# A change to a kernel

A Trainium2 kernel in Tile. Each change is traced through the code before it is run; then its result is given, and at the end why.

## The inputs

From the reference program:

~~~python
D_MODEL = 1024
BATCH = 1
SEQ = 512
DEPTH = 2
GRID_W = 64
CTX_LEN = 256
EPS = 1e-6
F_MIN = 1e-6
A_HEAD_DIM = 128
A_HEADS = D_MODEL // (2 * A_HEAD_DIM)
A_WIDTH = A_HEADS * A_HEAD_DIM
HGRN_CHUNK = 64
B_GROUPS = 4
B_WIDTH = D_MODEL - A_WIDTH
B_GROUP_DIM = B_WIDTH // B_GROUPS
B_CHUNK = 128
EV_IN = 5 * A_WIDTH + 2 * B_WIDTH
C_WIDTH = D_MODEL // 4
C_GROUPS = 4
C_GROUP_DIM = C_WIDTH // C_GROUPS
MLA_V_DIM = 128
MLA_HEADS = (D_MODEL - C_WIDTH) // MLA_V_DIM
MLA_NOPE = 128
MLA_ROPE = 64
MLA_QK = MLA_NOPE + MLA_ROPE
Q_LORA = 384
KV_LORA = 256
OD_IN = C_WIDTH + Q_LORA + KV_LORA + MLA_ROPE
ROPE_THETA = 10000.0
ATTN_BLOCK = 128
D_FF = 2816
CONV_W = 3
kernel_name = 'hybrid_flow_backbone'
~~~

The reference program's inputs, by name, type and shape:

~~~text
x: float32 [1, 512, 1024]
c: float32 [1, 1024]
ctx: float32 [1, 256, 1024]
c_ctx: float32 [1024]
ada_w: float32 [2, 1024, 6144]
ada_b: float32 [2, 6144]
norm_mix_w: float32 [2, 1024]
norm_ffn_w: float32 [2, 1024]
ev_w_in: float32 [1, 1024, 3584]
ev_lb_logits: float32 [1, 2, 512]
ev_onorm_w: float32 [1, 128]
ev_vnorm_w: float32 [1, 4, 128]
ev_ws: float32 [1, 4, 128, 128]
ev_bs: float32 [1, 4, 128]
ev_w_out: float32 [1, 1024, 1024]
od_w_in: float32 [1, 1024, 960]
od_qa_norm_w: float32 [1, 384]
od_w_qb: float32 [1, 384, 1152]
od_kva_norm_w: float32 [1, 256]
od_w_kvb: float32 [1, 256, 1536]
od_q_norm_w: float32 [1, 192]
od_k_norm_w: float32 [1, 192]
od_w_out: float32 [1, 1024, 1024]
ffn_w_up: float32 [2, 1024, 5632]
ffn_conv_w: float32 [2, 3, 2816]
ffn_conv_b: float32 [2, 2816]
ffn_w_down: float32 [2, 2816, 1024]
~~~

## The kernel

This version passes the check below. Parts that the changes do not touch are left out, as marked.

~~~python
import math
from collections import deque
from contextlib import ExitStack
import numpy as np
import concourse.bass as bass
import concourse.tile as tile
from concourse import mybir
from concourse._compat import with_exitstack
F32 = mybir.dt.float32
F32R = mybir.dt.float32r
I32 = mybir.dt.int32
U8 = mybir.dt.uint8
AF = mybir.ActivationFunctionType
ALU = mybir.AluOpType
AX = mybir.AxisListType
PSUM = bass.MemoryType.PSUM
P = 128
D = 1024
KD = D // P
NL = 512
NCX = 256
NT = NL + NCX
EPS = 1e-6
F_MIN = 1e-6
D_FF = 2816
NFF = D_FF // P
NH_A = 4
NH = 6
NFQ = 258
SEGS = ((NCX, NL), (0, NCX))
FF_GROUPS = ((3, 3, 3, 3, 3, 3, 4), (2, 4, 4, 4, 4, 4))
FF_PLAIN = (2, 3)
PROD_ON_V = ((2,), (0, 1, 2, 3))
PROD_OWN = ((6,), (0, 4, 5, 6))
PROD_UNITS = ((0,), (1, 2, 3), (4,), (5,), (6,))
PROD_USE = (0, 1, 2, 3, 4, 5, 6)
PROD_FIRST = (0, 1, 2, 3, 4, 5, 6)
def _ff_per(layer, g):
    return 8 // FF_GROUPS[layer][g]
def prod_order(layer, t):
    return PROD_FIRST if t == FF_PLAIN[layer] else PROD_USE
# ... lines 42 to 88 left out
def _ffn_chunks(layer):
    o = []
    groups, starts, seq = _ff_order(layer)
    for kind, i, *cs in seq:
        if kind == "up":
            o.append((f"up{layer}", i))
            o.append((f"up{layer}", NFF + i))
        else:
            for r in range(2 if i == len(groups) - 1 and layer == 0 else 1):
                o += [(f"down{layer}_{i}", c) for c in cs[0]]
    return o
def _ktile(w, c0, n):
    k = w.shape[0] // P
    return w[:, c0:c0 + n].reshape(k, P, n).transpose(1, 0, 2).reshape(P, k * n)
# ... lines 103 to 153 left out
CHUNK_F = {"ev_in": 1024, "ev_v": 1024, "ev_vp": 1024, "ev_out": 1024, "od_out": 1024, "up0": 1024,
# ... lines 155 to 159 left out
VEC = {}
# ... lines 161 to 166 left out
NVEC = _n
def cols(a):
    a = np.asarray(a).reshape(-1, P)
    return a.T
# ... lines 171 to 187 left out
NMSK = 5 * 32 + P
# ... lines 189 to 204 left out
NCST = P + 1
# ... lines 206 to 236 left out
def chunk_offsets():
    off = {}
    n = 0
    for key in chunk_order():
        if key not in off:
            off[key] = n
            n += P * CHUNK_F[key[0]]
    return off
class _Stream:
    def __init__(self, nc, w, raw_pool, hl_pool, order, offs, split, last_pool, sums):
# ... lines 247 to 252 left out
        while i < len(order):
            kind, t = order[i]
            if kind[:2] == "up" and FF_PLAIN[int(kind[2:])] <= t < NFF:
                for u in PROD_UNITS:
                    self.units.append((i, u))
# ... lines 258 to 265 left out
    def raw_own(self, key):
        return key[0] == "up1" and key[1] >= NFF + FF_PLAIN[1]
    def load(self, n):
        while self.n_dma < len(self.order):
# ... lines 270 to 277 left out
            else:
                t = self.raw_pool.tile([P, f], F32, tag="raw", name="raw")
# ... lines 280 to 283 left out
    def prep(self):
# ... lines 285 to 287 left out
        if u is None:
# ... lines 289 to 291 left out
            h = self.hl_pool.tile([P, f], F32R, tag="w", name="wh")
            l = self.hl_pool.tile([P, f], F32R, tag="w", name="wl")
# ... lines 294 to 297 left out
        else:
# ... lines 299 to 302 left out
            for j in u:
# ... lines 304 to 308 left out
                else:
                    w_ = self.hl_pool.tile([P, 1024], F32R, tag="w", name="wp")
# ... lines 311 to 318 left out
    def products(self, layer, u, g, v, ts):
        V, S, G = self.nc.vector, self.nc.scalar, self.nc.gpsimd
# ... lines 321 to 336 left out
    def ready(self):
        if self.n_unit == len(self.units):
            return False
        i, u = self.units[self.n_unit]
        used = sum(self.live.values())
        if u is None:
            return used <= 4 if any(len(k) == 3 for k in self.live) else len(self.live) < 2
        own = PROD_OWN[int(self.order[i][0][2:])]
        return used + len([j for j in u if j not in own]) <= 6 and not self.own & set(u)
    def next(self, key):
        assert self.items[self.pos] == key, (self.items[self.pos], key)
        if self.pos:
            k = self.items[self.pos - 1]
            self.live.pop(k)
            self.own -= set(k[2:])
        while key not in self.hl:
            self.prep()
        while self.ready():
            self.prep()
        self.pos += 1
        self.load(2 if self.part is None else 3)
        return self.hl.pop(key)
@with_exitstack
def backbone(ctx: ExitStack, tc, w, xt, ada, vec, cst, msk, rop, wst, bs, pew, out):
    nc = tc.nc
    V, S, G, T = nc.vector, nc.scalar, nc.gpsimd, nc.tensor
    cp = ctx.enter_context(tc.tile_pool(name="const", bufs=1))
    sm = ctx.enter_context(tc.tile_pool(name="small", bufs=4))
    wraw = ctx.enter_context(tc.tile_pool(name="wraw", bufs=3))
    whl = ctx.enter_context(tc.tile_pool(name="whl", bufs=6))
    tp = ctx.enter_context(tc.tile_pool(name="tmp", bufs=3))
    pp = ctx.enter_context(tc.tile_pool(name="psum", bufs=1, space=PSUM))
    def bank(tag):
        tag = "mm" if tag == "mm" else "aux"
        return pp.tile([P, 512], F32, tag=tag, name=tag, bufs=4)
    vt = cp.tile([P, NVEC], F32, name="vt")
    ct = cp.tile([P, NCST], F32, name="ct")
# ... lines 374 to 377 left out
    def vcol(name, j=0, n=1):
        o, wd = VEC[name]
        return vt[:, o + j:o + j + n]
    mods = [cp.tile([P, 48, 2], F32, name=f"mods{l}") for l in range(2)]
    xlp = ctx.enter_context(tc.tile_pool(name="xlp", bufs=1))
    lb = cp.tile([P, 8], F32, name="lb")
    omlb = cp.tile([P, 8], F32, name="omlb")
    sc_pad = cp.tile([P, KD, 32], F32, name="sc_pad")
    def rsqrt(v, y, n):
        with tc.high_priority(200):
            t = sm.tile([P, n], F32, tag=f"rst{n}", name="rst", bufs=1 if n > 64 else 2)
            yi, vi = y.bitcast(I32), v.bitcast(I32)
            V.tensor_scalar(yi, vi, 1, None, op0=ALU.logical_shift_right)
            V.tensor_scalar(yi, yi, -1, 0x5F3759DF, op0=ALU.mult, op1=ALU.add)
            for _ in range(3):
                V.tensor_tensor(t[:], v, y, op=ALU.mult)
                V.scalar_tensor_tensor(t[:], t[:], -0.5, y, op0=ALU.mult, op1=ALU.mult)
                V.scalar_tensor_tensor(y, t[:], 1.5, y, op0=ALU.add, op1=ALU.mult)
# ... lines 396 to 407 left out
    def split(kind, raw, h, l):
        S.copy(h, raw)
        e = G if kind in on_pool else V
        e.tensor_tensor(l, raw, h.bitcast(F32), op=ALU.subtract)
    on_pool = {"dft_c", "ev_v", "qb_a", "qb_b", "kvb_k", "kvb_v", "od_out", "ev_out", "dft_t", "down0_3", "od_f", "od_q", "od_kv", "ev_in", "ev_vp", "up0", "up1"}
    on_pool |= {f"down{l}_{g}" for l in range(2) for g in range(len(FF_GROUPS[l]) - 1)} | {"down1_3"}
    ws = _Stream(nc, w, wraw, whl, chunk_order(), chunk_offsets(), split, lambda l, dt=F32R: last_pool[l](dt),
                 lambda l, n: sum_pool[l](n))
    def mm3(ps, a, b, first, last):
        T.matmul(ps, a[0], b[0], start=first, stop=False)
        T.matmul(ps, a[0], b[1], start=False, stop=False)
        T.matmul(ps, a[1], b[0], start=False, stop=last)
    bg = {"gla": deque(), "ada": deque(), "sum": deque()}
    def advance(kind):
        q = bg[kind]
        while q:
            try:
                next(q[0])
                return True
            except StopIteration:
                q.popleft()
        return False
    def drain(kind):
        while advance(kind):
            pass
    n_tick = [0]
    def tick():
        n_tick[0] += 1
        advance("gla")
        if n_tick[0] % 2:
            advance("ada")
    l0 = ExitStack()
    ap_ = l0.enter_context(tc.tile_pool(name="adap", bufs=3))
    sp = l0.enter_context(tc.tile_pool(name="slots", bufs=10))
    lx = ExitStack()
    xcp = lx.enter_context(tc.tile_pool(name="xcp", bufs=1, side="right"))
    spx = lx.enter_context(tc.tile_pool(name="slotsx", bufs=8, side="right"))
    l0c = l0.enter_context(tc.tile_pool(name="l0c", bufs=1))
    mk = l0c.tile([P, NMSK], U8, name="mk")
    wstt = l0c.tile([P, 512], F32, tag="sum0", name="wstt")
    bsb = l0c.tile([P, 512], F32, tag="sum1", name="bsb")
    ada_raw = {}
    ada_seq = [(l, g, k, hf if l or g else 1 - hf) for l in range(2) for g in range(3) for k in range(KD)
               for hf in range(2)]
    ada_n = [0]
    def ada_load(upto):
        while ada_n[0] < min(upto, len(ada_seq)):
            i = ada_n[0]
            if i < 8:
                t = spx.tile([P, 1024], F32, tag="X", name="ada_t")
            elif i < 13:
                t = sp.tile([P, 1024], F32, tag="S", name="ada_t")
            else:
                t = ada_late(i) if i >= 64 else ap_.tile([P, 1024], F32, tag="ada", name="ada_t")
            nc.sync.dma_start(t[:], ada[ada_seq[i]])
            ada_raw[i] = t
            ada_n[0] += 1
    def ada_group(l, g, rest):
        base = (l * 3 + g) * 16
        ps = bank("ad")
        for k in range(KD):
            for hf in range(2):
                i = base + 2 * k + hf
                ada_load(i + 1)
                t = ada_raw.pop(i)
                for j in range(2):
                    q = 2 * hf + j
                    T.matmul(ps[32 * q:32 * q + 32, :], sc_pad[:, k, :], t[:, j * 512:(j + 1) * 512],
                             start=(k == 0), stop=(k == KD - 1))
            ada_load(min(base + 2 * k + 5, 64 if base < 64 else 96))
            for _ in range(rest):
                yield
        asb = tp.tile([P, 512], F32, tag="t2k", name="asb")
        S.copy(asb[:], ps[:])
        pt = bank("ad")
        for b in range(4):
            T.transpose(pt[:, b * P:(b + 1) * P], asb[:, b * P:(b + 1) * P], ident)
        o = mods[l][:, g * 16:(g + 1) * 16, :].rearrange("p (j b) c -> p b j c", b=4)
        i0 = pt[:].rearrange("p (b j r) -> p b j r", b=4, r=32)[:, :, :, 0:2]
        i1 = vcol("ada_b", l * 48 + g * 16, 16).rearrange("p (j b) -> p b j", b=4).unsqueeze(3)
        for b in range(4):
            V.tensor_tensor(o[:, b], i0[:, b], i1[:, b].to_broadcast([P, 4, 2]), op=ALU.add)
        yield
    class Norm:
        def __init__(self, x, n):
            self.x, self.n = x, n
            self.acc = tp.tile([P, n], F32, tag=f"acc{n}", name="acc", bufs=1)
        def add(self, k):
            x = self.x(k)
            if k == 0:
                S.activation(self.acc[:], x, AF.Square)
                return
            t = tp.tile([P, self.n], F32, tag="t2k", name="sq")
            S.activation(t[:], x, AF.Square)
            V.tensor_tensor(self.acc[:], self.acc[:], t[:], op=ALU.add)
        def stats(self, *more):
            ps = bank("sc")
            rows = []
            for m in (self,) + more:
                m.row = len(rows)
                rows += [m.acc[:, r * P:(r + 1) * P] for r in range(m.n // P)]
            n = len(rows)
            for r, a in enumerate(rows):
                T.matmul(ps[:, r:r + 1], a, ones, start=True, stop=True)
            v = tp.tile([P, n], F32, tag="nv", name="nv", bufs=1)
            self.y = tp.tile([P, n], F32, tag=f"ny{self.n}", name="ny", bufs=1)
            V.tensor_scalar(v[:], ps[:, 0:n], 1.0 / D, EPS, op0=ALU.mult, op1=ALU.add)
            rsqrt(v[:], self.y[:], n)
            for m in more:
                m.y = self.y
        def spread(self):
            self.r = bank("sc")
            for r in range(self.n // P):
                T.matmul(self.r[:, r * P:(r + 1) * P], self.y[:, self.row + r:self.row + r + 1].to_broadcast([P, P]),
                         ident,
                         start=True, stop=True)
        def modulate(self, k, w1, sh, dst):
            n = self.n
            t = tp.tile([P, n], F32, tag="t2k", name="mt")
            V.scalar_tensor_tensor(t[:], self.x(k), w1, self.r[:, 0:n], op0=ALU.mult, op1=ALU.mult)
            S.activation(dst[0], t[:], AF.Identity, bias=sh)
            V.scalar_tensor_tensor(dst[1], t[:], sh, dst[0].bitcast(F32), op0=ALU.add, op1=ALU.subtract)
    def scale_vec(name, l, which, dst):
        sc = mods[l][:, which * 8:which * 8 + 8, :]
        nw = vcol(name, l * 8, 8).unsqueeze(2).to_broadcast([P, 8, 2])
        V.scalar_tensor_tensor(dst, sc, 1.0, nw, op0=ALU.add, op1=ALU.mult)
    def xseg(s):
        return (lambda k: xl[:, k, :]) if s == 0 else (lambda k: xc[:, k, :])
    def load_x():
        xl = xlp.tile([P, KD, NL], F32, tag="xl", name="xl")
        xc = xcp.tile([P, KD, NCX], F32, tag="xc", name="xc")
        for h in range(2):
            k = slice(4 * h, 4 * h + 4)
            nc.sync.dma_start(xl[:, k, :], xt[k, :, NCX:NT].rearrange("k p t -> p k t"))
        nc.sync.dma_start(xc[:], xt[:, :, 0:NCX].rearrange("k p t -> p k t"))
        return xl, xc
    x0 = [sp.tile([P, 2, NT], F32, tag="S", name="x0") for _ in range(KD // 2)]
    for k in range(KD):
        (nc.sync if k % 2 == 0 else nc.scalar).dma_start(x0[k // 2][:, k % 2, :], xt[k])
    ada_load(2)
    ws.load(1)
    ada_load(6)
    ws.load(3)
    ada_load(16)
    def x0seg(s):
        a, n = SEGS[s]
        return lambda k: x0[k // 2][:, k % 2, a:a + n]
    warm = bank("sc")
    for _ in range(36):
        T.matmul(warm[:, 0:P], ident, ident, start=True, stop=True)
    norms = [Norm(x0seg(s), SEGS[s][1]) for s in range(2)]
    for k in range(KD):
        for s in (1, 0):
            norms[s].add(k)
    w1 = cp.tile([P, 4, 8, 2], F32, name="w1")
    def xslot(dt=F32R):
        return sp.tile([P, 2, NT], dt, tag="S", name="slot")
    def xtile():
        return spx.tile([P, 2, NT], F32R, tag="X", name="xt")
    def sl(t, s):
        a, n = SEGS[s]
        return (t[:, 0, a:a + n], t[:, 1, a:a + n])
    quart = sm.tile([P, 2], F32, tag="quart", name="quart", bufs=1)
    V.tensor_tensor(quart[:], ident[:, 0:2], ident[:, 32:34], op=ALU.add)
    for q in (2, 3):
        V.tensor_tensor(quart[:], quart[:], ident[:, 32 * q:32 * q + 2], op=ALU.add)
    def first_mods(j):
        ps = bank("ad")
        for hf in (1, 0):
            t = ada_raw.pop(2 * j + 1 - hf)
            for k in range(KD):
                q = 32 * (k % 4)
                T.matmul(ps[q:q + 32, hf * P:(hf + 1) * P], sc_pad[:, k, :], t[:, k * P:(k + 1) * P],
                         start=k < 4, stop=k >= 4)
        a = tp.tile([P, 2, P], F32, tag="t2k", name="fm")
        S.copy(a[:].rearrange("p a b -> p (a b)"), ps[:, 0:2 * P])
        yield
        for hf in (1, 0):
            o = ps[:, 2 * P + 2 * hf:2 * P + 2 * hf + 2]
            T.matmul(o, a[:, hf, :], quart[:], start=True, stop=True)
            V.tensor_scalar(mods[0][:, 8 * hf + j, :], o, vcol("ada_b", 8 * hf + j), None, op0=ALU.add)
        V.scalar_tensor_tensor(w1[:, 0, j, :], mods[0][:, 8 + j, :], 1.0, vcol("nmix", j).to_broadcast([P, 2]),
                               op0=ALU.add, op1=ALU.mult)
        yield
    def first_x(j):
        x = xtile()
        for s in (1, 0):
            norms[s].modulate(j, w1[:, 0, j, s:s + 1], mods[0][:, j, s:s + 1], sl(x, s))
        X.append(x)
    AH = 2
    X = []
    pv = [bank("mm") for _ in range(4)] + [bank("sc") for _ in range(2)]
    rall = sp.tile([P, NT], F32, tag="S", name="rall")
    with tc.manual_schedule(engines={mybir.EngineType.PE}):
        norms[0].stats(norms[1])
        ahead = [first_mods(j) for j in range(KD)]
        next(ahead[0])
        next(ahead[0])
        for s in (1, 0):
            a, n = SEGS[s]
            norms[s].spread()
            V.tensor_copy(rall[:, a:a + n], norms[s].r[:, 0:n])
            norms[s].r = rall[:, a:a + n]
        first_x(0)
        next(ahead[1])
        next(ahead[1])
        for kk in range(4):
            wh, wl = ws.next(("ev_v", kk))
            for j in range(2):
                k = 2 * kk + j
                if k + 1 < KD:
                    first_x(k + 1)
                for c in range(6):
                    if c in (2, 4) and k + AH < KD:
                        next(ahead[k + AH])
                    a = (X[k][:, 0, c * P:(c + 1) * P], X[k][:, 1, c * P:(c + 1) * P])
                    mm3(pv[c][:], a, (wh[:, j * 512:(j + 1) * 512], wl[:, j * 512:(j + 1) * 512]),
                        k == 0, k == KD - 1)
    vv = [sp.tile([P, 3, 512], F32, tag="S", name="vv") for _ in range(2)]
    for l, g in ((0, 1), (0, 2), (1, 0)):
        bg["ada"].append(ada_group(l, g, 3))
    for c in range(6):
        S.copy(vv[c // 3][:, c % 3, :], pv[c][:])
    mk0 = sp.tile([P, NMSK], F32, tag="S", name="mk0")
    nc.scalar.dma_start(mk0[:], msk)
    G.tensor_copy(mk[:], mk0[:])
    nc.scalar.dma_start(wstt[:], wst)
    nc.scalar.dma_start(bsb[:], bs.to_broadcast([P, 512]))
    vtile = lambda c, h: vv[c // 3][:, c % 3, h * P:(h + 1) * P]
    def proj(key, src):
        wh, wl = ws.next(key)
        ps = (bank("mm"), bank("mm"))
        for k in range(KD):
            a = (wh[:, k * P:(k + 1) * P], wl[:, k * P:(k + 1) * P])
            for s in range(2):
                mm3(ps[s][:, 0:SEGS[s][1]], a, sl(src[k], s), k == 0, k == KD - 1)
            tick()
        return ps
    def gla(h, QG, FF, Y):
        q, sg = QG[:, 0, :], QG[:, 1, :]
        QQ, KK, SC = qk[:, 0:2, :], qk[:, 2:4, :], scr[:]
        def pick(a, off, dims):
            return bass.AP(a.tensor, a.offset + off, [list(a.ap[0])] + dims)
        V.tensor_scalar(KK, FF[:], -1.0, 1.0, op0=ALU.mult, op1=ALU.add)
        G.tensor_tensor(SC[:, 1, :], KK[:, 0, :], KK[:, 1, :], op=ALU.add)
        V.tensor_tensor(QQ[:, 0, :], q, FF[:, 1, :], op=ALU.mult)
        V.tensor_tensor(QQ[:, 1, :], q, FF[:, 0, :], op=ALU.mult)
        yield
        yield
        near = tp.tile([P, 6, 32], F32, tag="nv", name="near", bufs=1)
        def blocks(rhs):
            ps = bank("sc")
            for c in range(6):
                for u in range(4):
                    a = c * P + 32 * u
                    T.matmul(ps[32 * u:32 * u + 32, c * 32:c * 32 + 32], SC[:, 1, a:a + 32], rhs(a),
                             start=True, stop=True)
            return ps[:, 0:192].rearrange("p (c t) -> p c t", c=6)
        S.copy(near[:], blocks(lambda a: q[:, a:a + 32]))
        def merge_k(m):
            S.copy(SC[:, 1, :].rearrange("p (b h m) -> p b h m", h=2, m=m),
                   pick(KK, 0, [[2 * m, NT // (2 * m)], [NT + m, 2], [1, m]]))
        merge_k(1)
        yield
        yield
        for lv in range(7):
            m = 1 << lv
            nb = NT // (2 * m)
            dd = [[2 * m, nb], [NT + m, 2], [1, m]]
            if lv < 5:
                dims = [[2 * m, 16 // m], [NT + m, 2], [1, m]]
                ps = blocks(lambda a: pick(QQ, a, dims))
                V.copy_predicated(near[:], mk[:, 32 * lv:32 * lv + 32].unsqueeze(1).to_broadcast([P, 6, 32]), ps)
            else:
                dims = [[2 * m, P // (2 * m)], [NT + m, 2], [1, m]]
                for s, (a0, n) in enumerate(SEGS):
                    ps = bank("sc")
                    nj = n // P
                    for j in range(nj):
                        T.matmul(ps[:, j * P:(j + 1) * P], SC[:, 1, a0 + j * P:a0 + (j + 1) * P],
                                 pick(QQ, a0 + j * P, dims), start=True, stop=True)
                    if lv == 5:
                        S.copy(SC[:, 0, a0:a0 + n], ps[:, 0:n])
                    else:
                        V.copy_predicated(SC[:, 0, a0:a0 + n].rearrange("p (c t) -> p c t", c=nj),
                                          mk[:, 160:160 + P].unsqueeze(1).to_broadcast([P, nj, P]),
                                          ps[:, 0:n].rearrange("p (c t) -> p c t", c=nj))
                if lv == 5:
                    for u in range(4):
                        r = slice(32 * u, 32 * u + 32)
                        S.copy(SC[r, 0, :].rearrange("p (c t) -> p c t", c=6)[:, :, r], near[r])
            qa = pick(QQ, 0, dd)
            V.tensor_tensor(qa, qa, pick(FF[:], NT + m, [[2 * m, nb], [-(NT + m), 2], [0, m]]), op=ALU.mult)
            ka = pick(KK, 0, dd)
            V.tensor_tensor(ka, ka, pick(FF[:], m, [[2 * m, nb], [NT - m, 2], [0, m]]), op=ALU.mult)
            ta = pick(FF[:], 0, [[NT, 2], [2 * m, nb]])
            V.tensor_tensor(ta, ta, pick(FF[:], m, [[NT, 2], [2 * m, nb]]), op=ALU.mult)
            if lv < 6:
                merge_k(2 * m)
            yield
            yield
        tot = sm.tile([P, 2, 6], F32, tag="tot", name="tot")
        V.tensor_copy(tot[:], pick(FF[:], 0, [[NT, 2], [P, 6]]))
        seqs = ((0, 1, 2, 3, 4, 5), (1, 0, 5, 4, 3, 2))
        items = [(d, i, seqs[d][i]) for d in range(2) for i in range(5)]
        KT = FF[:].rearrange("p a b -> p (a b)")
        for g0 in range(0, 10, 4):
            grp = items[g0:g0 + 4]
            ps = bank("st")
            for j, (d, i, c) in enumerate(grp):
                T.transpose(ps[:, j * P:(j + 1) * P], KK[:, d, c * P:(c + 1) * P], ident)
            S.copy(KT[:, g0 * P:(g0 + len(grp)) * P], ps[:, 0:len(grp) * P])
            yield
        st = KK.rearrange("p a b -> p (a b)")
        for g0 in range(0, 10, 4):
            grp = items[g0:g0 + 4]
            ps = bank("st")
            for j, (d, i, c) in enumerate(grp):
                T.matmul(ps[:, j * P:(j + 1) * P], KT[:, (g0 + j) * P:(g0 + j + 1) * P], vtile(c, h),
                         start=True, stop=True)
            for j, (d, i, c) in enumerate(grp):
                e = g0 + j
                if i == 0:
                    V.tensor_copy(st[:, e * P:(e + 1) * P], ps[:, j * P:(j + 1) * P])
                else:
                    V.scalar_tensor_tensor(st[:, e * P:(e + 1) * P], st[:, (e - 1) * P:e * P], tot[:, d, c:c + 1],
                                           ps[:, j * P:(j + 1) * P], op0=ALU.mult, op1=ALU.add)
            yield
        ss = sm.tile([P, 6], F32, tag="ss", name="ss")
        rr = sm.tile([P, 6], F32, tag="rr", name="rr")
        po = []
        for s, (a0, n) in enumerate(SEGS):
            ps = bank("sc")
            for j in range(n // P):
                c = a0 // P + j
                o = ps[:, j * P:(j + 1) * P]
                more = [(d, seqs[d].index(c)) for d in range(2) if seqs[d].index(c) > 0]
                T.matmul(o, SC[:, 0, c * P:(c + 1) * P], vtile(c, h), start=True, stop=not more)
                for x, (d, i) in enumerate(more):
                    e = d * 5 + i - 1
                    T.matmul(o, QQ[:, 1 - d, c * P:(c + 1) * P], st[:, e * P:(e + 1) * P],
                             start=False, stop=x == len(more) - 1)
            for j in range(n // P):
                c = a0 // P + j
                junk = tp.tile([P, P], F32, tag="t2k", name="junk")
                S.activation(junk[:], ps[:, j * P:(j + 1) * P], AF.Square, accum_out=ss[:, c:c + 1])
            po.append(ps)
            yield
        V.tensor_scalar(ss[:], ss[:], 1.0 / P, EPS, op0=ALU.mult, op1=ALU.add)
        rsqrt(ss[:], rr[:], 6)
        for s, (a0, n) in enumerate(SEGS):
            nj = n // P
            V.tensor_tensor(SC[:, 1, a0:a0 + n].rearrange("p (c t) -> p c t", c=nj),
                            po[s][:, 0:n].rearrange("p (c t) -> p c t", c=nj),
                            rr[:, a0 // P:a0 // P + nj].unsqueeze(2).to_broadcast([P, nj, P]), op=ALU.mult)
        yield
        Y[h] = xslot()
        for s, (a0, n) in enumerate(SEGS):
            ps = bank("sc")
            for j in range(n // P):
                c = a0 + j * P
                T.transpose(ps[:, j * P:(j + 1) * P], SC[:, 1, c:c + P], ident)
            V.scalar_tensor_tensor(q[:, a0:a0 + n], ps[:, 0:n], vcol("onorm"), sg[:, a0:a0 + n],
                                   op0=ALU.mult, op1=ALU.mult)
            yh, yl = sl(Y[h], s)
            S.copy(yh, q[:, a0:a0 + n])
            G.tensor_tensor(yl, q[:, a0:a0 + n], yh.bitcast(F32), op=ALU.subtract)
        yield
    Y = [None] * KD
    qk = xlp.tile([P, 4, NT], F32, tag="xl", name="qk")
    scr = xcp.tile([P, 2, NT], F32, tag="xc", name="scr")
    for h in range(NH_A):
        QG = xslot(F32)
        FF = xslot(F32)
        for part in (0, 2, 3, 4):
            ps = proj(("ev_in", part * 4 + h), X)
            for s, (a0, n) in enumerate(SEGS):
                p_ = ps[s][:, 0:n]
                if part in (0, 4):
                    d = QG[:, 0 if part == 0 else 1, a0:a0 + n]
                    S.activation(d, p_, AF.Sigmoid)
                    V.tensor_tensor(d, p_, d, op=ALU.mult)
                else:
                    dr = part - 2
                    d = FF[:, dr, a0:a0 + n]
                    S.activation(d, p_, AF.Sigmoid)
                    j = dr * 4 + h
                    V.tensor_scalar(d, d, omlb[:, j:j + 1], lb[:, j:j + 1], op0=ALU.mult, op1=ALU.add)
                    V.tensor_scalar(d, d, F_MIN, None, op0=ALU.max)
        drain("gla")
        bg["gla"].append(gla(h, QG, FF, Y))
    vp = [sp.tile([P, 3, 512], F32, tag="S", name="vp") for _ in range(2)]
    ms = sm.tile([P, 24], F32, tag="ms", name="ms")
    mr = sm.tile([P, 24], F32, tag="mr", name="mr")
    for r in range(2):
        pv = [bank("mm") for _ in range(3)]
        for kk in range(4):
            wh, wl = ws.next(("ev_vp", kk))
            for c in range(3):
                for j in range(2):
                    k = 2 * kk + j
                    t0 = (3 * r + c) * P
                    a = (X[k][:, 0, t0:t0 + P], X[k][:, 1, t0:t0 + P])
                    mm3(pv[c][:], a, (wh[:, j * 512:(j + 1) * 512], wl[:, j * 512:(j + 1) * 512]),
                        k == 0, k == KD - 1)
                tick()
        for c in range(3):
            S.activation(vp[r][:, c, :], pv[c][:], AF.Gelu_apprx_tanh)
            t = tp.tile([P, 512], F32, tag="t2k", name="vsq")
            S.activation(t[:], vp[r][:, c, :], AF.Square)
            e = (3 * r + c) * 4
            V.tensor_reduce(ms[:, e:e + 4], t[:].rearrange("p (g d) -> p g d", g=4), axis=AX.X, op=ALU.add)
    V.tensor_scalar(ms[:], ms[:], 1.0 / P, EPS, op0=ALU.mult, op1=ALU.add)
    rsqrt(ms[:], mr[:], 24)
# ... lines 822 to 825 left out
    for g in range(4):
        ps = proj(("ev_in", 20 + g), X)
        U = xcp.tile([P, 2, NT], F32, tag="xc", name="U")
# ... lines 829 to 849 left out
    def residual(xs, ps, gate):
        V.scalar_tensor_tensor(xs, ps, gate, xs, op0=ALU.mult, op1=ALU.add)
    def residual(xs, ps, gate):
        V.scalar_tensor_tensor(xs, ps, gate, xs, op0=ALU.mult, op1=ALU.add)
    def out_pass(key, nk, src, dst, gcol, each, chunks=None):
        per = 8 // nk
        for m in range(KD):
            if chunks is not None and m // per not in chunks:
                continue
            if m % per == 0:
                wh, wl = ws.next((key, m // per))
            d = dst(m)
            ps = [bank("mm") for _ in d]
# ... lines 863 to 872 left out
    def mod_hook(nrm, w1c, shc, dst, extra):
        def each(m):
            if m == 0:
                nrm.stats()
            extra(m)
            if m == 2:
                nrm.spread()
            if m >= 2:
                for k in range(8 * (m - 2) // 6, 8 * (m - 1) // 6):
                    nrm.modulate(k, w1c(k), shc(k), dst(k))
        return each
    def ffn(layer, X, src, parts, late, down_last):
# ... lines 885 to 889 left out
        def up(t, first):
            ch = [ws.next((f"up{layer}", t))]
            if first:
                ch.append(ws.next((f"up{layer}", NFF + t)))
            ps = [[bank("mm") for _ in range(nbanks)] for _ in range(1)]
            def mms(i, s, k0=0, k1=KD):
                c0, b, bc, n = parts[s]
                wh, wl = ch[i]
                for k in range(k0, k1):
                    mm3(ps[i][b][:, bc:bc + n], (wh[:, k * P:(k + 1) * P], wl[:, k * P:(k + 1) * P]), src(X[k], s),
                        k == 0, k == KD - 1)
# ... lines 901 to 913 left out
            else:
                for i in range(2):
                    if i:
                        ch.append(ws.next((f"up{layer}", NFF + t)))
                        ps.append([bank("mm") for _ in range(nbanks)])
                    for k in range(KD):
# ... lines 920 to 930 left out
        def whole(x):
            return (x[:, 0, 0:nw], x[:, 1, 0:nw])
# ... lines 933 to 935 left out
        def tv(i, kk):
            if layer and i < 2:
                return X[4 * i + kk][:, :, nw:nw + nh]
            t = tt[(0 if layer else 2 * i) + kk // 2][:].rearrange("p a b -> p (a b)")[:, 0:4 * nh]
            return t.rearrange("p (k s n) -> p k s n", k=2, s=2)[:, kk % 2]
# ... lines 941 to 958 left out
        def replace(t4):
            for kk in range(4):
                x = X[kk]
                S.copy(x[:, 0, n2], t4[:, kk, :])
                G.tensor_tensor(x[:, 1, n2], t4[:, kk, :], x[:, 0, n2].bitcast(F32), op=ALU.subtract)
        def xq(k0, n):
            return [(X[k0 + kk][:, 0, n], X[k0 + kk][:, 1, n]) for kk in range(4)]
        def up_products(t, gate):
            ts = [[(tv(i, kk)[:, 0, :], tv(i, kk)[:, 1, :]) for kk in range(4)] for i in range(3)]
            rhs = [xq(0, n1), ts[1], xq(4, n2), ts[0], ts[2], xq(4, n1), xq(0, n2)]
            def product(j, ps):
                h, l = ws.next((f"up{layer}", t, j))
                for kk in range(4):
                    mm3(ps[:, 0:nh], (h[:, kk * P:(kk + 1) * P], l[:, kk * P:(kk + 1) * P]), rhs[j][kk],
                        kk == 0, kk == 3)
                return ps[:, 0:nh]
            def add(o, a, b):
                V.tensor_tensor(o, a, b, op=ALU.add)
            b1, b2, b4, b3 = bank("mm"), bank("mm"), bank("aux"), bank("aux")
            u = tp.tile([P, nh], F32, tag="t2k", name="u")
            w_ = tp.tile([P, nh], F32, tag="t2k", name="w")
# ... lines 980 to 993 left out
        for kind, i, *cs in seq:
            if kind == "up" and i >= plain:
                gate = t1tile()
                u, w_ = up_products(i, gate)
# ... lines 998 to 1055 left out
        def late():
            nr[1].spread()
            for k in range(KD):
                nr[1].modulate(k, w1[:, w1i, k, 1:2], mods[shl][:, shi + k, 1:2], sl(Xn[k], 1))
        return Xn, (nr[1].stats, late)
    X, late = two_pass("ev_out", KD, Y4, 0, 16, 1, "nffn", 4, 0, 24, xtile, False)
    t1tile = lambda: ap_.tile([P, NT], F32, tag="ada", name="t1")
    ttile = xslot
    def sums0(n):
        if n == 1:
            return [tp.tile([P, 512], F32, tag="t2k", name="sum")[:]]
        return [l0c.tile([P, 512], F32, tag=f"sum{i}", name="sum")[:] for i in range(2)] + \
            [tp.tile([P, 512], F32, tag="acc512", name="sum", bufs=1)[:]]
    sum_pool[0] = sums0
    last_pool[0] = lambda dt: ap_.tile([P, 1024], dt, tag="ada", name="wp")
# ... lines 1071 to 1073 left out
    def down_last0(key, n, pairs):
        drain("ada")
        res["X"], res["late"] = two_pass(key, n, pairs, 0, 40, 2, "nmix", 1, 1, 0, xtile, True)
# ... lines 1077 to 1079 left out
    lp = ctx.enter_context(tc.tile_pool(name="l1", bufs=17))
    l1p = ctx.enter_context(tc.tile_pool(name="l1p", bufs=4))
    def lt(dt=F32R):
        return lp.tile([P, 2, NL], dt, tag="L", name="lt")
    def hl_out(h, l, ps):
        S.copy(h, ps)
        V.tensor_tensor(l, ps, h.bitcast(F32), op=ALU.subtract)
    def hl_scaled(h, l, ps, wcol):
        S.activation(h, ps, AF.Copy, scale=wcol)
        V.scalar_tensor_tensor(l, ps, wcol, h.bitcast(F32), op0=ALU.mult, op1=ALU.subtract)
    def sumsq(ps, acc):
        junk = tp.tile([P, 384], F32, tag="t2k", name="junk")
        S.activation(junk[:, 0:ps.shape[-1]], ps, AF.Square, accum_out=acc)
    def rstd(ssq, n, scale):
        r = sm.tile([P, n], F32, tag="rsd", name="rsd")
        if isinstance(scale, float):
            V.tensor_scalar(ssq, ssq, scale, EPS, op0=ALU.mult, op1=ALU.add)
        rsqrt(ssq, r[:], n)
        return r
    def rope(dst, src, heads):
# ... lines 1100 to 1102 left out
        tmp = tp.tile([P, 2, n, 2, 16], F32, tag="t2k", name="rope")
# ... lines 1104 to 1112 left out
    def tok_proj(name, n, tiles, banks, between):
        for kk in range(4):
            if kk in between:
                between[kk]()
            wh, wl = ws.next((name, kk))
            for c, b in zip(tiles, banks):
                for j in range(2):
                    k = 2 * kk + j
                    a = (X[k][:, 0, c * P:(c + 1) * P], X[k][:, 1, c * P:(c + 1) * P])
                    mm3(b[:, 0:n], a, (wh[:, j * n:(j + 1) * n], wl[:, j * n:(j + 1) * n]), k == 0, k == KD - 1)
    pf = [bank("mm") for _ in range(4)]
    tok_proj("od_f", 256, range(2, 6), pf, {2: late[0]})
    XF = [lt() for _ in range(2)]
# ... lines 1126 to 1131 left out
    ks = sm.tile([P, 12], F32, tag="ks", name="ks")
# ... lines 1133 to 1144 left out
    def kv_pair(k, lat):
        if lat:
            return kvl[k][:, 0, :], kvl[k][:, 1, :]
        t = kvl[2][:, k, :]
        return t[:, 0:NCX], t[:, NCX:2 * NCX]
    def turn_kv(k):
        for s, (a0, n) in enumerate(SEGS):
            ps = bank("sc")
            for j in range(n // P):
                c = a0 // P + j
                t = kvr[c][:, k * P:(k + 1) * P] if k < 2 else kp2[:, c].rearrange("p g d -> p (g d)")
                T.transpose(ps[:, j * P:(j + 1) * P], t, ident)
            if k < 2:
                h, l = kv_pair(k, s == 0)
                hl_scaled(h, l, ps[:, 0:n], vcol("kva", k))
            else:
                hl_out(kpe[:, 0, a0:a0 + n], kpe[:, 1, a0:a0 + n], ps[:, 0:n])
# ... lines 1162 to 1164 left out
    kp = ctx.enter_context(tc.tile_pool(name="l1k", bufs=9, side="right"))
    l1c = ctx.enter_context(tc.tile_pool(name="l1c", bufs=1, side="right"))
    pewb = l1c.tile([P, 128], F32, name="pewb")
    nc.scalar.dma_start(pewb[:], pew.to_broadcast([P, 128]))
    rope_t = l1c.tile([P, 512], F32, name="rope_t")
    nc.scalar.dma_start(rope_t[:], rop)
    rope6 = rope_t[:].rearrange("p (s j g a i) -> p s j g a i", s=2, j=4, g=2, a=2)
    def kt(dt=F32R):
        return kp.tile([P, 2, NT], dt, tag="K", name="kt")
    qs = sm.tile([P, 4], F32, tag="qs", name="qs")
    qtmp = []
    for j in range(4):
        t = l1p.tile([P, NT], F32, tag="P", name="qt")
# ... lines 1178 to 1184 left out
    def turn_q(k):
        ps = bank("st")
        for j in range(4):
            T.transpose(ps[:, j * P:(j + 1) * P], qtmp[j][:, k * P:(k + 1) * P], ident)
        hl_scaled(ql[k][:, 0, :], ql[k][:, 1, :], ps[:], vcol("qa", k))
    kpe = kt()
    kp0 = tp.tile([P, 6, 64], F32, tag="t2k", name="kp0")
# ... lines 1192 to 1198 left out
    A = []
    Y = []
    def fourier_tokens():
        pd = [bank("mm") for _ in range(4)]
        for kk in range(4):
            wh, wl = ws.next(("dft_t", kk))
            for i in range(4):
                c, s = divmod(i, 2)
# ... lines 1207 to 1213 left out
    def fourier_channels():
        wh, wl = ws.next(("dft_c", 0))
        for c in range(2):
            y = lt()
# ... lines 1218 to 1222 left out
            e = tp.tile([P, NFQ], F32, tag="t2k", name="even")
            t = tp.tile([P, NL], F32, tag="t2k", name="yf")
# ... lines 1225 to 1233 left out
    s28 = [sm.tile([P, 28], F32, tag="s28", name="s28", bufs=2) for _ in range(2)]
    r28 = [sm.tile([P, 28], F32, tag="r28", name="r28", bufs=2) for _ in range(2)]
    def queries(p, out):
# ... lines 1237 to 1239 left out
        s16 = s28[p % 2][:, 0:16].rearrange("p (a b) -> p a b", b=4)
        ca, cb = ws.next(("qb_a", p)), ws.next(("qb_b", p))
        for j in range(4):
            ps = bank("mm")
# ... lines 1244 to 1256 left out
    def stats(p, c0, c1):
        with tc.high_priority(200):
            v = s28[p % 2]
            if c0 == 0:
                v4 = v[:, 0:16].rearrange("p (a b) -> p a b", b=4)
                V.tensor_scalar(v4[:, :, 0:2], v4[:, :, 0:2], 1.0 / 128, EPS, op0=ALU.mult, op1=ALU.add)
                V.tensor_scalar(v4[:, :, 2:4], v4[:, :, 2:4], 1.0 / 64, EPS, op0=ALU.mult, op1=ALU.add)
            if c1 == 28:
                V.tensor_scalar(v[:, 16:28], v[:, 16:28], 1.0 / 128, EPS, op0=ALU.mult, op1=ALU.add)
            rsqrt(v[:, c0:c1], r28[p % 2][:, c0:c1], c1 - c0)
    def scale_queries(p, rq, rp, s16):
        r = r28[p % 2][:, 0:16].rearrange("p (a b) -> p a b", b=4)
        pe = rp[:, 0, :].rearrange("p (j g d) -> p j g d", j=4, g=2)
        p8 = rp[:, 0, :].rearrange("p (n d) -> p n d", n=8)
        V.tensor_tensor(pe, pe, r[:, :, 2:4].unsqueeze(3).to_broadcast([P, 4, 2, 64]), op=ALU.mult)
        V.tensor_tensor(p8, p8, pewb[:, 0:64].unsqueeze(1).to_broadcast([P, 8, 64]), op=ALU.mult)
        rope(rp[:, 1, :].rearrange("p (n d) -> p n d", n=8), p8, 2)
        q4 = rq.rearrange("p j (g d) -> p j g d", g=2)
        G.tensor_tensor(q4, q4, r[:, :, 0:2].unsqueeze(3).to_broadcast([P, 4, 2, P]), op=ALU.mult)
# ... lines 1276 to 1295 left out
    def keys(p, out):
        raw = [lt(F32) for _ in range(2)]
        rk = [raw[c // 2][:, c % 2, :] for c in range(3)]
        s12 = s28[p % 2][:, 16:28]
        ck = ws.next(("kvb_k", p))
        for x in range(3):
            ps = bank("mm")
# ... lines 1303 to 1314 left out
    def scale_keys(p, rk, s12):
        r = r28[p % 2][:, 16:28]
        for x in range(3):
            t = rk[x].rearrange("p (g d) -> p g d", g=4)
            (G if x == 1 else V).tensor_tensor(t, t, r[:, 4 * x:4 * x + 4].unsqueeze(2).to_broadcast([P, 4, P]), op=ALU.mult)
# ... lines 1320 to 1346 left out
    def project_v(p):
        vt_ = [kt() for _ in range(2)]
        v4 = [vt_[c // 3][:].rearrange("p a (b c) -> p (a b) c", c=256)[:, 2 * (c % 3):2 * (c % 3) + 2, :]
              for c in range(6)]
        cv = ws.next(("kvb_v", p))
        for c0 in range(0, 6, 2):
            ps = bank("mm")
# ... lines 1354 to 1365 left out
    def run(gen):
        for _ in gen:
            pass
    def ada_late(i):
        if i >= 80:
            return lp.tile([P, 1024], F32, tag="L", name="ada_t")
        return kt(F32)[:].rearrange("p a b -> p (a b)")[:, 0:1024]
    def fill(n):
        for _ in range(n):
            advance("ada")
# ... lines 1376 to 1400 left out
    def steps(n):
        for _ in range(n):
            advance("pj")
    def scores(p, i, j, bc):
# ... lines 1405 to 1413 left out
        m = sm.tile([P, 8], F32, tag="mx", name="mx")
# ... lines 1415 to 1418 left out
        e = l1p.tile([P, NT], F32, tag="P", name="pr")
# ... lines 1420 to 1425 left out
    def turn(es, g):
        ps = bank("sc")
        for x in range(2):
            for u in range(2):
                T.transpose(ps[:, (2 * x + u) * P:(2 * x + u + 1) * P], es[u][:, (2 * g + x) * P:(2 * g + x + 1) * P],
                            ident)
        t = kt()[:, :, 0:NL]
        hl_out(t[:, 0, :], t[:, 1, :], ps[:])
        return t
    def pv(unit, t, g, po):
        p, i, hf = unit
        v4 = pairs[p][2]
        for x in range(2):
            v = v4[2 * g + x]
            c = slice(x * 256, (x + 1) * 256)
            mm3(po[:, 0:256], (v[:, 0, i * P:(i + 1) * P], v[:, 1, i * P:(i + 1) * P]), (t[:, 0, c], t[:, 1, c]),
                2 * g + x == 0, 2 * g + x == 5)
# ... lines 1443 to 1447 left out
    def finish_unit(unit, t, po):
        pv(unit, t, 2, po)
        p, i, hf = unit
        if hf == 0:
            yh[2 * p + i] = lt()
        y = yh[2 * p + i]
        c = slice(hf * 256, (hf + 1) * 256)
        hl_out(y[:, 0, c], y[:, 1, c], po[:, 0:256])
        if hf == 1:
            Y.append(y)
    for un in units + [None]:
# ... lines 1459 to 1463 left out
        if pend is not None:
            finish_unit(*pend)
            pend = None
        if un is not None and un[1:] == (0, 0):
            if un[0]:
                project_v(un[0])
# ... lines 1470 to 1477 left out
        if prev is not None:
# ... lines 1479 to 1486 left out
            pend = (prev[0], t2, po)
        if un is not None and un[1:] == (1, 1):
            drain("pj")
        for _ in range(4):
# ... lines 1491 to 1499 left out
    X = [kt() for _ in range(KD)]
    def src(x, s):
        return (x[:, 0, half[s]], x[:, 1, half[s]])
# ... lines 1503 to 1506 left out
    def late1():
        nr[1].spread()
        for k in range(KD):
            nr[1].modulate(k, w1c(k), shc(k), src(X[k], 1))
    t1tile = lambda: l1p.tile([P, NT], F32, tag="P", name="t1")
    acttile = ttile = lt
    def sums1(n):
        if n == 1:
            return [tp.tile([P, 512], F32, tag="t2k", name="sum")[:]]
        t = kt(F32)[:].rearrange("p a b -> p (a b)")
        return [t[:, i * 512:(i + 1) * 512] for i in range(3)]
    sum_pool[1] = sums1
    last_pool[1] = lambda dt: lp.tile([P, 1024], dt, tag="L", name="wp")
    xdst = lambda m: [xl[:, m, :]]
    def down_last1(key, n, prs):
        out_pass(key, n, prs, xdst, lambda m, s: mods[1][:, 40 + m, 0:1],
                 lambda m: nc.sync.dma_start(out[m * P:(m + 1) * P, :], xl[:, m, :]))
    ffn(1, X, src, [(0, 0, 0, 256), (256, 0, 256, 256)], (nr[1].stats, late1), down_last1)
_NAMES = ("w", "xt", "ada", "vec", "cst", "msk", "rop", "wst", "bs", "pew")
def kernel(**inputs):
# ... lines 1527 to 1531 left out
    for name in _NAMES:
        a = np.ascontiguousarray(laid[name])
        arrays[f"in_{name}_dram"] = a
        args.append(nc.dram_tensor(f"in_{name}_dram", a.shape, mybir.dt.from_np(a.dtype), kind="ExternalInput").ap())
    args.append(nc.dram_tensor("out_0_dram", (D, NL), F32, kind="ExternalOutput").ap())
# ... lines 1537 to 1541 left out
~~~

## The check

Each version is built for the chip and then run in the instruction-level simulator with its race detector on. The run must end, and the outputs must be finite and agree with the reference within bounds. A version can fail by a data race, a semaphore race, a deadlock, NaN or inf, wrong values, a read of memory that it has not written, or a refusal by the build. The simulator fills memory that was never written with NaN and refuses most reads of bytes that still belong to an earlier tile. Tile gives a tile its slot at its first write; tiles of one tag take their slots in the order in which the code first writes them, while other ready work may be reordered; a deadlock over slots is found when the kernel is built.

## Change 1, to the kernel above

~~~diff
--- before.py
+++ after.py
@@ -610,14 +610,15 @@
             norms[s].r = rall[:, a:a + n]
         first_x(0)
         next(ahead[1])
-        next(ahead[1])
         for kk in range(4):
             wh, wl = ws.next(("ev_v", kk))
             for j in range(2):
                 k = 2 * kk + j
-                if k + 1 < KD:
-                    first_x(k + 1)
                 for c in range(6):
+                    if c == min(k, 1) ^ 1 and k + 1 < KD:
+                        if k == 0:
+                            next(ahead[1])
+                        first_x(k + 1)
                     if c in (2, 4) and k + AH < KD:
                         next(ahead[k + AH])
                     a = (X[k][:, 0, c * P:(c + 1) * P], X[k][:, 1, c * P:(c + 1) * P])
~~~

### Trace

1. There is one hunk, inside the PE `manual_schedule` block. (a) The second `next(ahead[1])` before the `kk` loop is removed. (b) `first_x(k + 1)` at the head of each `k` is removed. (c) Inside the `c` loop, a branch on `c == min(k, 1) ^ 1 and k + 1 < KD` runs `next(ahead[1])` when `k == 0`, then `first_x(k + 1)`. Touched: one `ad` bank (pool tag `aux`, 4 slots), `t2k` tiles (3 slots), `X` slots (8), `mods[0]`, `w1`. Shapes do not change.

2. When does the branch fire? `^` binds tighter than `==`, so the test is `c == (min(k,1) ^ 1)`. For k=0 this is 0^1=1, so c=1. For k=1 it is 1^1=0, so c=0, and likewise up to k=6. For k=7, `k + 1 < KD` is 8<8, false. So `first_x(1)` to `first_x(7)` each run once, and with `first_x(0)` there are eight `X.append` calls in order.

3. For k≥1 the branch at c=0 stands before `mm3` of c=0, and `c in (2, 4)` is false there. This is exactly the old place, so the emitted order for k=1..7 is unaltered. Only k=0 differs: `mm3(pv[0])` now comes before the quart matmuls of `ahead[1]` and before `first_x(1)`.

4. How many times is each generator advanced? `first_mods` has two yields. `ahead[0]`: twice before the loop. `ahead[1]`: once before, once at k=0, c=1. `ahead[k+2]`: at c=2 and c=4 for k=0..5, thus 2..7, twice each. No `StopIteration` arises, and none is left half done.

5. Does `first_x(1)` read `w1[:, 0, 1, ...]` and `mods[0][:, 1, ...]` before they are written? Mods columns 1 and 9 and `w1[:, 0, 1]` come from the second part of `first_mods(1)`, traced on the line directly ahead of `first_x(1)`. The read-after-write edges are therefore recorded. `first_x(2)` at k=1, c=0 follows the second part of `ahead[2]` at k=0, c=4. `first_x(7)` at k=6 follows `ahead[7]`, finished at k=5, c=4.

6. Is `X[k]` present where `mm3` indexes it? At k=0, c=0 only `X[0]` is needed, appended before the loop. `X[1]` is appended at k=0, c=1 and first read at k=1, c=0.

7. Can the fixed PE order now close a cycle through the `aux` slots? First writes: `warm`, the stats bank, ad0, r(s=1), r(s=0), ad1, ad2 at c=2, `pv[4]`, `pv[5]`, ad3. That sequence equals the old one, because the moved code first-writes no bank. What changes is that ad1 stays held across three matmuls into `pv[0]`, which is an `mm` bank. Those need `X[0]` and `wh`/`wl`. `X[0]` rests on `rall` and ad0's results; the weights rest on DMA and the split. Neither needs the second part of `ahead[1]`. Ad1 is then finished at c=1, ahead of ad2's first write at c=2. At k=1, c=2 the two slots besides `pv[4]` and `pv[5]` serve ad3, as before.

8. The `t2k` tag has 3 slots. First writes are a0, two `mt` for x0, a1, two `mt` for x1, a2: the same order. a1 lives until the quart matmuls, and the `mt` tiles of x0 end with V and S work on `X[0]`. The `mm3` placed between takes no `t2k` tile. No cycle.

9. `ws.next(("ev_v", 0))` is now traced before the second part of `ahead[1]`. The body of `prep` is partly left out; the visible split uses `S.copy` and a Pool subtract from `raw` into `w` tiles. No visible operand is `mods`, `w1` or an ad bank. The `X` slots hold ada tiles 0..7: `ahead[0]` frees 0 and 1, the first part of `ahead[1]` frees 2 and 3, all before the loop. That covers `X[0]` and `X[1]`.

10. Could the interposed matmuls disturb `has_written`? By the Trainium skill's PSUM page, `first_mm` clears bits only over the output's bank and its quadrants. `pv[0]` with start=True clears its own `mm` bank. The groups in ad1 were already closed and copied to `a`; the quart matmuls start anew at columns 256..259 and are read there by V. The `pv[0]` group resumes at k=1 with start=False, and nothing else starts in its bank meanwhile.

11. The riskiest access is `first_x(1)` reading `w1` and `mods[0]` at k=0, c=1; it is closed by `next(ahead[1])` immediately above it. Arithmetic and accumulation order per bank stay the same, and slot order is unchanged, so the forecast is a pass.

Verdict before the run: it passes the check (chance of passing: 96 in 100).

### Result

The version passed the check. It also gave the right result on a Trainium2 chip.

## Why change 1 passed

A near version read memory that it had not written, or went out of bounds:

~~~text
RuntimeError: Attempt to read data for sbuf tensor w1_245 (id: 55) accessed memory that's uninitialized
~~~

From that version to this one:

~~~diff
--- before.py
+++ after.py
@@ -615,9 +615,9 @@
             for j in range(2):
                 k = 2 * kk + j
-                if k + 1 < KD:
-                    first_x(k + 1)
                 for c in range(6):
-                    if c == 1 and k == 0:
-                        next(ahead[1])
+                    if c == min(k, 1) ^ 1 and k + 1 < KD:
+                        if k == 0:
+                            next(ahead[1])
+                        first_x(k + 1)
                     if c in (2, 4) and k + AH < KD:
                         next(ahead[k + AH])
~~~

`first_x(k + 1)` calls `norms[s].modulate`, which reads `w1[:, 0, j, s:s + 1]` and `mods[0][:, j, s:s + 1]`. For j=1 only the second part of `first_mods(1)` writes these. Dependencies follow the order in which the code emits accesses, so a read emitted before its only writer has nothing to wait for.

The near version kept `first_x(k + 1)` at the head of each `k`, but ran the second `next(ahead[1])` only at `c == 1 and k == 0`. At k=0 `first_x(1)` was thus emitted before the writes of w1 and mods column 1. The message names `w1_245` as uninitialized and gives no instruction pair, but `first_x(1)` is the only early reader that those lines create.

This version puts `first_x(k + 1)` in the same branch, directly after `next(ahead[1])`. `min(k, 1) ^ 1` is 1 for k=0 and 0 for k=1..6, so the later calls stay in their old place ahead of the first `mm3`. Their columns come from `ahead[k + AH]`, which finishes at c=4 of the trip before `first_x` reads them. The first `mm3` of k=0 needs only `X[0]`, and `X[1]` is appended at c=1, before k=1 reads it.

The deciding rule is from the code and the message.

The trace in hindsight. The forecast was right. Step 5 decided it: it set the writer of `w1[:, 0, 1]` ahead of its reader, and step 11 named that same access as the riskiest, which is where the near version broke. Recounted: branch trips, generator advances (two each for 0 to 7), aux and t2k first-write orders, ada tiles 0 to 3, quart columns 256..259. Step 9 rested partly on the left-out body of `prep`. The pass settles the slot doubts of steps 7 and 8, since a cycle would have stopped the build, and the chip run also gave the right result.

To carry over. When a generator's advance that writes a tile and the call that reads it are moved apart or together, check for each index that the write is still emitted before the read, the first trip above all.
